# A change to a kernel

A Trainium2 kernel in Tile for eight cores. Each change is traced through the code before it is run; then its result is given, and at the end why.

## The inputs

From the reference program:

~~~python
D_MODEL = 1024
BATCH = 1
SEQ = 256
DEPTH = 2
MIX_WIDTH = D_MODEL
GMLP_WIDTH = MIX_WIDTH // 2
N_GMLP_HEADS = 8
GMLP_HEAD_DIM = GMLP_WIDTH // N_GMLP_HEADS
CHUNK = 128
DIFF_WIDTH = MIX_WIDTH - GMLP_WIDTH
N_DIFF_HEADS = 4
DIFF_V_DIM = DIFF_WIDTH // N_DIFF_HEADS
DIFF_HEAD_DIM = DIFF_V_DIM // 2
BLOCK_Q = 128
IN_WIDTH = 2 * GMLP_WIDTH + 3 * DIFF_WIDTH
D_FF = ((8 * D_MODEL // 3 + 127) // 128) * 128
N_EXPERTS = 8
TOP_K = 2
D_FF_EXPERT = D_FF
N_DENSE = (DEPTH + 1) // 2
N_MOE = DEPTH // 2
N_MOD = 6
EPS = 1e-6
kernel_name = "hybrid_gmlp_diffattn_moe_adaln"
_drawn_inputs = setup_float32
def setup_float32(seed: int = 0) -> dict:
    key = jax.random.key(0)
    ks = jax.random.split(key, 32)
    f32 = jnp.float32
    nrm = lambda k, shape, s: jax.random.normal(k, shape, f32) * s
    D = D_MODEL
    return {
        "x": nrm(ks[0], (BATCH, SEQ, D), 1.0),
        "c": nrm(ks[1], (BATCH, D), 1.0),
        "w_ada": nrm(ks[2], (DEPTH, D, N_MOD * D), 0.5 * D ** -0.5),
        "b_ada": nrm(ks[3], (DEPTH, N_MOD * D), 0.02),
        "norm1_g": 1.0 + nrm(ks[4], (DEPTH, D), 0.02),
        "norm2_g": 1.0 + nrm(ks[5], (DEPTH, D), 0.02),
        "w_in": nrm(ks[6], (DEPTH, D, IN_WIDTH), D ** -0.5),
        "w_out": nrm(ks[7], (DEPTH, MIX_WIDTH, D), MIX_WIDTH ** -0.5),
        "gmlp_vnorm_g": 1.0 + nrm(ks[8], (DEPTH, GMLP_WIDTH), 0.02),
        "gmlp_ws": nrm(ks[9], (DEPTH, N_GMLP_HEADS, CHUNK, CHUNK), CHUNK ** -0.5),
        "gmlp_bs": 1.0 + nrm(ks[10], (DEPTH, N_GMLP_HEADS, CHUNK), 0.1),
        "lam_q1": nrm(ks[11], (DEPTH, DIFF_HEAD_DIM), 0.1),
        "lam_k1": nrm(ks[12], (DEPTH, DIFF_HEAD_DIM), 0.1),
        "lam_q2": nrm(ks[13], (DEPTH, DIFF_HEAD_DIM), 0.1),
        "lam_k2": nrm(ks[14], (DEPTH, DIFF_HEAD_DIM), 0.1),
        "diff_subln_g": 1.0 + nrm(ks[15], (DEPTH, DIFF_V_DIM), 0.02),
        "ffn_w_gate": nrm(ks[16], (N_DENSE, D, D_FF), D ** -0.5),
        "ffn_w_up": nrm(ks[17], (N_DENSE, D, D_FF), D ** -0.5),
        "ffn_w_down": nrm(ks[18], (N_DENSE, D_FF, D), D_FF ** -0.5),
        "w_router": nrm(ks[19], (N_MOE, D, N_EXPERTS), D ** -0.5),
        "moe_w_gate": nrm(ks[20], (N_MOE, N_EXPERTS, D, D_FF_EXPERT), D ** -0.5),
        "moe_w_up": nrm(ks[21], (N_MOE, N_EXPERTS, D, D_FF_EXPERT), D ** -0.5),
        "moe_w_down": nrm(ks[22], (N_MOE, N_EXPERTS, D_FF_EXPERT, D), D_FF_EXPERT ** -0.5),
        "final_g": 1.0 + nrm(ks[23], (D,), 0.02),
    }
def setup_float32(seed=0):
    import zlib
    import numpy as np
    out = dict(_drawn_inputs(seed))
    spreads = {}
    factors = {'norm1_g': 7.039,
     'norm2_g': 3.762,
     'gmlp_vnorm_g': 8.0,
     'lam_q1': 4.446,
     'lam_k1': 4.929,
     'lam_q2': 6.103,
     'lam_k2': 5.383,
     'diff_subln_g': 25.076,
     'final_g': 8.525}
    for name, (base, spread) in spreads.items():
        noise = np.random.default_rng([zlib.crc32(name.encode()), seed]).standard_normal(out[name].shape)
        drawn = base * np.exp(spread * noise) if base else spread * noise
        out[name] = __import__('jax').numpy.asarray(drawn.astype(out[name].dtype))
    for name, factor in factors.items():
        out[name] = (out[name] * factor).astype(out[name].dtype)
    return out
def setup_inputs():
    return {k: jnp.asarray(v).astype(jnp.bfloat16) for k, v in setup_float32(0).items()}
~~~

## The kernel

This version passes the check below. Parts that the changes do not touch are left out, as marked.

~~~python
import math
from concourse import bass, mybir
F32 = mybir.dt.float32
F16 = mybir.dt.float16
BF = mybir.dt.bfloat16
I32 = mybir.dt.int32
ACT = mybir.ActivationFunctionType
ALU = mybir.AluOpType
AX = mybir.AxisListType
ALLC = ("core_a", "core_b", "hbm")
G = [list(range(8))]
EPS = 1e-6
XS = 1.0 / 16.0
HS = 1.0 / 16.0
GC = 2.0 * 0.7978845608028654 * 0.044715
CAP = 96
NF = 22
# ... lines 18 to 21 left out
        "w_out": (None, None, ALLC),
        "gmlp_ws": (None, ALLC, None, None),
        "gmlp_bs": (None, ALLC, None),
        "gmlp_vnorm_g": (None, ALLC),
        "final_g": (ALLC,),
        "ffn_w_gate": (None, None, ALLC),
        "ffn_w_up": (None, None, ALLC),
        "ffn_w_down": (None, ALLC, None),
        "w_router": (None, ALLC, None),
        "moe_w_gate": (None, ALLC, None, None),
        "moe_w_up": (None, ALLC, None, None),
        "moe_w_down": (None, ALLC, None, None),
    }
# ... lines 35 to 46 stand in the diff
            return cc, cc.sems[i], cc.remote_dma_broadcast_einops(dst, src, remote_sem=cc.sems[i], repeat=pattern), dst
        def a2a(cc, i, dst, src, pattern="R p S f -> S p R f"):
            return cc, cc.sems[i], cc.remote_dma_broadcast_einops(dst, src, remote_sem=cc.sems[i], rearrange=pattern), dst
        def arrive(h):
            cc, sem, inc, dst = h
# ... lines 52 to 64 stand in the diff
        vecs = T([64, 128], BF, "vecs")
        S.dma_start(out=vecs[32:44, :], in_=ins["b_ada"][:, :].rearrange("l (k p) -> (l k) p", p=128))
        S.dma_start(out=vecs[0:16, :], in_=ins["norm1_g"][:, :].rearrange("l (k p) -> (l k) p", p=128))
        x_nat = T([128, 2, 1024], BF, "x_nat", "hid1")
        S.dma_start(out=x_nat[:], in_=ins["x"][0].rearrange("(t p) d -> p t d", p=128))
        S.dma_start(out=vecs[16:32, :], in_=ins["norm2_g"][:, :].rearrange("l (k p) -> (l k) p", p=128))
        S.dma_start(out=vecs[44:46, :], in_=ins["diff_subln_g"][:, :])
        S.dma_start(out=vecs[46:48, 0:64], in_=ins["gmlp_vnorm_g"][:, :])
        ws = T([128, 2, 128], BF, "ws")
        lamv = T([128, 4, 2, 64], BF, "lamv", "qT")
        bsB = T([64, 2, 128], BF, "bsB")
        wr = T([128, 8], BF, "wr")
        fgB = T([128, 128], BF, "fgB")
        wada = [None, None]
        win = [None, None]
        wo = [None, None]
        def load_ada(l):
            wada[l] = T([128, 8, 768], BF, f"wada{l}", "wada")
            src = ins["w_ada"][l].rearrange("(p j) f -> p j f", j=8)
            for h in range(2):
                sl = slice(384 * h, 384 * h + 384)
                bulk(wada[l][:, :, sl], src[:, :, sl])
        def load_in(l):
            win[l] = T([128, 8, 512], BF, f"win{l}", "win")
            wv = ins["w_in"][l].rearrange("(k p) f -> p k f", p=128)
            bulk(win[l][:, :, 384:512], wv[:, :, bass.ds((spid // 2) * 128 + 1536, 128)])
            bulk(win[l][:, :, 256:384], wv[:, :, bass.ds((spid // 2) * 128 + 1024, 128)])
            bulk(win[l][:, :, 64:128], wv[:, :, bass.ds(spid * 64 + 512, 64)])
            bulk(win[l][:, :, 128:256], wv[:, :, bass.ds((spid // 2) * 128 + 2048, 128)])
            bulk(win[l][:, :, 0:64], wv[:, :, bass.ds(spid * 64, 64)])
        def load_out(l):
            wo[l] = (T([64, 8, 128], BF, f"woa{l}", "woa"), T([128, 4, 128], BF, f"wob{l}", "wob"))
            bulk(wo[l][0][:], ins["w_out"][l, 0:512].rearrange("(h p) f -> p h f", p=64))
            bulk(wo[l][1][:], ins["w_out"][l, 512:1024].rearrange("(h p) f -> p h f", p=128))
        fgu = T([128, 2, 8, 352], BF, "fgu")
        fg, fu = fgu[:, 0], fgu[:, 1]
        fd = T([128, 3, 1024], BF, "fd")
        mg = T([128, 8, NF * 128], BF, "mg")
        mu = T([128, 8, NF * 128], BF, "mu")
        def load_gu(f):
            sl = slice(f * 256, f * 256 + 256)
            for dst, n in ((mg, "moe_w_gate"), (mu, "moe_w_up")):
                for k in (0, 4):
# ... lines 108 to 120 stand in the diff
        V.memset(eps_c[:], EPS)
        ident_f = T([128, 128], F32, "ident_f")
        GP.memset(ident_f[:], 0.0)
        GP.affine_select(out=ident_f[:], in_=ident_f[:], compare_op=ALU.not_equal, fill=1.0, base=0, pattern=[[-1, 128]], channel_multiplier=1)
        ident_b = T([128, 128], BF, "ident_b")
# ... lines 126 to 133 stand in the diff
        iota_i = T([128, 3 * CAP], I32, "iota_i", "sq")
        GP.iota(iota_i[:], pattern=[[1, 3 * CAP]], base=1, channel_multiplier=0)
        iota = T([128, 3 * CAP], F32, "iota")
        V.tensor_copy(iota[:], iota_i[:])
        band = T([128, 384], BF, "band", "eva")
        GP.memset(band[:], 0.0)
        GP.affine_select(out=band[:], in_=band[:], compare_op=ALU.is_ge, fill=-1e30, base=128, pattern=[[-1, 384]], channel_multiplier=1)
        vpid = V.partition_id()
        maskb = T([128, 256], BF, "maskb")
        V.tensor_copy(maskb[:], band[:, bass.ds((1 - vpid % 2) * 128, 256)])
        ones8 = T([64, 128], F32, "ones8")
        V.memset(ones8[:], 0.125)
        sel8 = T([64, 8], F32, "sel8")
        V.tensor_reduce(out=sel8[:], in_=ident_f[0:64, 0:64].rearrange("p (r e) -> p e r", e=8), axis=AX.X, op=ALU.add)
        GP.dma_start(out=ws[:], in_=ins["gmlp_ws"][:, 0].rearrange("l t s -> t l s"))
        for i, n in enumerate(("lam_q1", "lam_k1", "lam_q2", "lam_k2")):
            GP.dma_start(out=lamv[:, i], in_=ins[n][:, :].unsqueeze(0).broadcast_to([128, 2, 64]))
        GP.dma_start(out=bsB[:], in_=ins["gmlp_bs"][:, 0, :].unsqueeze(0).broadcast_to([64, 2, 128]))
        GP.dma_start(out=wr[:], in_=ins["w_router"][0])
        GP.dma_start(out=fgB[:], in_=ins["final_g"][:].unsqueeze(0).broadcast_to([128, 128]))
        ps = PS((128, 64), BF)
        PE.transpose(ps[:, 0:48], vecs[0:48, :], ident_b[0:48, 0:48])
        vT = T([128, 64], F32, "vT")
        V.tensor_scalar(out=vT[:, 0:32], in0=ps[:, 0:32], scalar1=XS, scalar2=None, op0=ALU.mult)
        V.tensor_copy(vT[:, 32:46], ps[:, 32:46])
        V.tensor_copy(vT[0:64, 46:48], ps[0:64, 46:48])
        lam_init = [0.8 - 0.6 * math.exp(-0.3 * l) for l in range(2)]
        def sigmoid_neg(out, in_, scale=1.0, bias=None):
            if bias is None:
                S.activation(out, in_, ACT.Exp, scale=scale)
# ... lines 164 to 194 stand in the diff
            g1 = T([128, 8], F32, f"gs1_{l}")
            V.scalar_tensor_tensor(out=g1[:], in0=mf[:, 8:16], scalar=1.0, in1=vT[:, 8 * l : 8 * l + 8], op0=ALU.add, op1=ALU.mult)
            g2 = T([128, 8], F32, f"gs2_{l}")
            V.scalar_tensor_tensor(out=g2[:], in0=mf[:, 32:40], scalar=1.0, in1=vT[:, 16 + 8 * l : 24 + 8 * l], op0=ALU.add, op1=ALU.mult)
            h1 = T([128, 8], F16, f"shh1_{l}")
            V.tensor_copy(h1[:], mf[:, 0:8])
            h2 = T([128, 8], F16, f"shh2_{l}")
            V.tensor_copy(h2[:], mf[:, 24:32])
            ow = T([128, 5], F32, f"own{l}")
            V.tensor_copy(ow[:, 0:1], mf[:, bass.ds(vpid + 16, 1)])
            V.tensor_copy(ow[:, 1:2], mf[:, bass.ds(vpid + 40, 1)])
            V.tensor_copy(ow[:, 2:3], g1[:, bass.ds(vpid, 1)])
            V.tensor_copy(ow[:, 3:4], g2[:, bass.ds(vpid, 1)])
# ... lines 208 to 214 stand in the diff
        V.memset(eps_x[:], EPS * XS * XS)
        NX = 1024.0 / (XS * XS)
        xT = T([128, 8, 256], BF, "xT", "recv")
        ssq0 = T([128, 2], F32, "ssq0")
        sqj = T([128, 1024], F32, "sqj", "part")
        for t in range(2):
            ps = PS((128, 8, 128), BF)
            for k in range(8):
# ... lines 223 to 229 stand in the diff
        rsB = T([128, 256], F32, "rsB")
        rs_of(rsP[:], ssq0[:], NX, eps_x)
        ps = PS((128, 256))
        for t in range(2):
            diag = T([128, 128], F32, "diag", bufs=2)
            V.tensor_scalar(out=diag[:], in0=ident_f[:], scalar1=rsP[:, t : t + 1], scalar2=None, op0=ALU.mult)
            PE.matmul(ps[:, t * 128 : (t + 1) * 128], ones_f[:], diag[:], start=True, stop=True)
        V.tensor_copy(rsB[:], ps[:])
        modulation_use(0)
        xh = T([128, 8, 256], F16, "xh")
        xl = T([128, 8, 256], F16, "xl")
        for k in range(8):
            if k % 2:
# ... lines 243 to 255 stand in the diff
        V.tensor_tensor(out=nlam[:], in0=le[:, 1], in1=le[:, 0], op=ALU.subtract)
        for l in range(2):
            V.tensor_scalar(out=nlam[:, l : l + 1], in0=nlam[:, l : l + 1], scalar1=-lam_init[l], scalar2=None, op0=ALU.add)
            V.tensor_scalar(out=vT[:, 44 + l : 45 + l], in0=vT[:, 44 + l : 45 + l], scalar1=1.0 - lam_init[l], scalar2=None, op0=ALU.mult)
        wsT = T([128, 2, 128], BF, "wsT")
        for l in range(2):
            ps = PS((128, 128), BF)
            PE.transpose(ps[:], ws[:, l, :], ident_b[:])
            V.tensor_copy(wsT[:, l, :], ps[:])
            GP.affine_select(out=wsT[:, l, :], in_=wsT[:, l, :], compare_op=ALU.is_ge, fill=0.0, base=0, pattern=[[1, 128]], channel_multiplier=-1)
        eva = T([64, 8, 256], F16, "eva")
# ... lines 267 to 279 stand in the diff
            bps = PS((128, 8))
            for n, (a, b) in enumerate(((256, 384), (0, 64))):
                for k in range(8):
                    PE.matmul(bps[0 : b - a, n : n + 1], W[:, k, a:b], shh1[l][:, k : k + 1], start=k == 0, stop=k == 7)
            bq[l] = T([128, 2], F32, f"bq{l}")
            V.tensor_scalar(out=bq[l][:, 0:1], in0=bps[:, 0:1], scalar1=0.125, scalar2=None, op0=ALU.mult)
            V.tensor_copy(bq[l][0:64, 1:2], bps[0:64, 1:2])
            shB = T([128, 8, 128], F16, "shB", "t1", 2)
            V.tensor_copy(shB[:], shh1[l][:].unsqueeze(2).broadcast_to([128, 8, 128]))
            bn = PS((128, 192))
            for k in range(8):
                PE.matmul(bn[:], shB[:, k, :], W[:, k, 64:256], start=k == 0, stop=k == 7)
            bnat[l] = T([128, 192], F32, f"bnat{l}", "bnat")
            V.tensor_copy(bnat[l][:], bn[:])
        def mixer(l, hook):
            W = win[l]
# ... lines 296 to 335 stand in the diff
            gss = T([128, 2], F32, "gss")
            for t in range(2):
                S.activation(gt[:, t, :], gg[:, t, :], ACT.Square, accum_out=gss[:, t : t + 1])
            rs_of(gss[:], gss[:], 64.0, eps_c)
# ... lines 340 to 352 stand in the diff
                va = T([64, 2, 128], F32, "va")
                V.scalar_tensor_tensor(
                    out=va[:], in0=vmp[0:64, :].rearrange("p (c t) -> p c t", c=2), scalar=vT[0:64, 46 + l : 47 + l],
                    in1=bsB[:, l, :].unsqueeze(1).broadcast_to([64, 2, 128]), op0=ALU.mult, op1=ALU.add)
# ... lines 357 to 393 stand in the diff
        st = T([8, 520], F32, "st")
        stg = T([64, 520], F32, "stg")
        GP.memset(st[:], 0.0)
        wrf = T([128, 8], F32, "wrf")
        GP.tensor_copy(wrf[:], wr[:])
        def stats(router=False):
            sq = T([128, 256], F32, "sq")
# ... lines 401 to 407 stand in the diff
                ps = PS((8, 260))
                PE.matmul(ps[:, 0:256], wrf[:], xf[:], start=True, stop=True)
                S.copy(st[:, 256:512], ps[:, 0:256])
# ... lines 411 to 417 stand in the diff
                PE.matmul(ps[:, t : t + 1], stg[:, t * 128 : (t + 1) * 128], ones8[:, 0:1], start=True, stop=True)
            rs_of(rsP[:], ps[:], NX, eps_x)
        def send_norm(scol, lo, extra=None):
            with group([xh[:], stg[:]] + ([xl[:]] if lo else []) + ([extra[0]] if extra else []), 3 if lo or extra else 2) as cc:
# ... lines 422 to 428 stand in the diff
                    hs.append(bcast(cc, 2, xl[:], lw[:]))
                hs.append(bcast(cc, 1, stg[:, 0:n], st[:, 0:n], "R e t -> S (R e) t"))
                if extra:
# ... lines 432 to 472 stand in the diff
            sg = T([128, 256], F32, "sg", bufs=2)
            sigmoid_neg(sg[0:n], t1[0:n, 0], -1.0)
            V.tensor_tensor(out=t1[0:n, 1], in0=ps[0:n, 1], in1=rs2[0:n], op=ALU.mult)
            V.scalar_tensor_tensor(out=t1[0:n, 1], in0=t1[0:n, 1], scalar=bg[0:n, ft, 1:2], in1=t1[0:n, 0], op0=ALU.add, op1=ALU.mult)
            V.tensor_tensor(out=hid0[0:n, ft, :], in0=t1[0:n, 1], in1=sg[0:n], op=ALU.mult)
        part = T([128, 2, 8, 128], F16, "part")
# ... lines 479 to 484 stand in the diff
                for b in range(0, 8, 4):
                    ps = PS((128, 4, 128))
                    for i in range(4):
                        for ft, (o, n) in enumerate(FT):
# ... lines 489 to 500 stand in the diff
                PE.matmul(ps[:, t * 128 : (t + 1) * 128], ident_h[:], recv[:, t, r, :], start=r == 0, stop=r == 7)
        V.scalar_tensor_tensor(out=x_own[:], in0=ps[:], scalar=g2s[:], in1=x_own[:], op0=ALU.mult, op1=ALU.add)
        md_spec = [(0, 4, "md0"), (4, 5, "fgu"), (9, 3, "fd"), (12, 6, "wada"), (18, 4, "win")]
        mds = [T([128, n, 1024], BF, f"md{a}", tg) for a, n, tg in md_spec]
        for (a, n, _), t in zip(md_spec, mds):
            for o in range(n):
                f = a + o
                bulk(t[:, o], ins["moe_w_down"][0, 0, f * 128 : (f + 1) * 128])
        def mdf(ft):
# ... lines 510 to 531 stand in the diff
        V.tensor_copy(sth[:], stg[:, 512:513].broadcast_to([64, 128]))
        ps = PS((128, 8))
        PE.matmul(ps[:], sth[:], sel8[:], start=True, stop=True)
        V.tensor_copy(lgb[:], ps[:])
        ps = PS((128, 2, 8))
        for t in range(2):
            PE.matmul(ps[:, t, :], stg[:, 256 + t * 128 : 256 + (t + 1) * 128], sel8[:], start=True, stop=True)
        lg = T([128, 2, 8], F32, "lg")
        m8 = T([128, 2, 8], F32, "m8")
        lo = T([128, 2, 2], F32, "lo")
        for t in range(2):
            V.scalar_tensor_tensor(out=lg[:, t, :], in0=ps[:, t, :], scalar=rsP[:, t : t + 1], in1=lgb[:], op0=ALU.mult, op1=ALU.add)
            V.max(out=m8[:, t, :], in_=lg[:, t, :])
        mask = T([128, 2], F32, "mask")
        V.tensor_tensor(out=mask[:], in0=lg[:, :, bass.ds(vpid, 1)].rearrange("p t o -> p (t o)"), in1=m8[:, :, 1], op=ALU.is_ge)
        maskh = T([128, 2], BF, "maskh")
        V.tensor_copy(maskh[:], mask[:])
        pos = PS((128, 4))
        PE.matmul(pos[:, 0:1], upper[:], maskh[:, 0:1], start=True, stop=True)
        PE.matmul(pos[:, 1:2], upper[:], maskh[:, 1:2], start=True, stop=False)
        PE.matmul(pos[:, 1:2], ones_b[:], maskh[:, 0:1], start=False, stop=True)
        PE.matmul(pos[:, 2:3], ones_b[:], maskh[:, 0:1], start=True, stop=False)
        PE.matmul(pos[:, 2:3], ones_b[:], maskh[:, 1:2], start=False, stop=True)
        posm = T([128, 2], F32, "posm")
        V.tensor_tensor(out=posm[:], in0=pos[:, 0:2], in1=mask[:], op=ALU.mult)
        cnt = T([1, 1], I32, "cnt")
        V.tensor_copy(cnt[:], pos[0:1, 2:3])
        V.tensor_tensor(out=lo[:, :, 0], in0=lg[:, :, bass.ds(vpid, 1)].rearrange("p t o -> p (t o)"), in1=m8[:, :, 0], op=ALU.subtract)
        V.tensor_tensor(out=lo[:, :, 1], in0=m8[:, :, 1], in1=m8[:, :, 0], op=ALU.subtract)
        S.activation(lo[:], lo[:], ACT.Exp)
        gate = T([128, 2], F32, "gate")
        V.tensor_scalar(out=gate[:], in0=lo[:, :, 1], scalar1=1.0, scalar2=None, op0=ALU.add)
        V.reciprocal(gate[:], gate[:])
        V.tensor_tensor(out=gate[:], in0=gate[:], in1=lo[:, :, 0], op=ALU.mult)
        shsel = shf2[1]
        def expert(p):
            slots = iota[:, p * CAP : (p + 1) * CAP]
            Pr = T([128, 2, CAP], F16, "Pr")
            Pg = T([128, 2, CAP], F16, "Pg")
            for t in range(2):
                V.tensor_scalar(out=Pr[:, t, :], in0=slots, scalar1=posm[:, t : t + 1], scalar2=rsP[:, t : t + 1], op0=ALU.is_equal, op1=ALU.mult)
            hs = T([128, 8, CAP], F16, "hs")
            for k0 in range(0, 8, 4):
                ps = PS((128, 4, CAP))
# ... lines 576 to 578 left out
                V.tensor_tensor(out=hs[:, k0 : k0 + 4, :], in0=ps[:], in1=shsel[:, k0 : k0 + 4].unsqueeze(2).broadcast_to([128, 4, CAP]), op=ALU.add)
            for t in range(2):
                V.tensor_scalar(out=Pg[:, t, :], in0=slots, scalar1=posm[:, t : t + 1], scalar2=gate[:, t : t + 1], op0=ALU.is_equal, op1=ALU.mult)
            PgT = T([CAP, 256], F16, "PgT")
            ps = PS((128, 256), F16)
            for t in range(2):
                PE.transpose(ps[0:CAP, t * 128 : (t + 1) * 128], Pg[:, t, :], ident_h[:])
            V.tensor_copy(PgT[:], ps[0:CAP, :])
            hid = T([128, NF, CAP], F16, "hid", "hid1")
            for f in range(0, NF, 2):
                ps = PS((128, 2, 2, CAP))
                for j in range(2):
                    for i, w in enumerate((mg, mu)):
# ... lines 592 to 596 left out
                sigmoid_neg(sg[:], gl[:], -1.0)
                V.scalar_tensor_tensor(out=gl[:], in0=ps[:, 1], scalar=HS, in1=gl[:], op0=ALU.mult, op1=ALU.mult)
                V.tensor_tensor(out=hid[:, f : f + 2, :], in0=gl[:], in1=sg[:], op=ALU.mult)
            od = [PS((128, 512)) for _ in range(2)]
            for ft in range(NF):
                for h in range(2):
                    PE.matmul(od[h][0:CAP, :], hid[:, ft, :], mdf(ft)[:, h * 512 : (h + 1) * 512], start=ft == 0, stop=ft == NF - 1)
            osel = T([CAP, 1024], F16, "osel")
            V.tensor_copy(osel[:, 0:512], od[0][0:CAP, :])
            S.copy(osel[:, 512:1024], od[1][0:CAP, :])
            for t in range(2):
                for b in range(0, 8, 4):
                    ps = PS((128, 4, 128))
                    for i in range(4):
                        PE.matmul(ps[:, i, :], osel[:, (b + i) * 128 : (b + i + 1) * 128], PgT[:, t * 128 : (t + 1) * 128], start=True, stop=True)
                    dst = part[:, t, b : b + 4, :]
                    if p:
                        V.tensor_tensor(out=dst, in0=ps[:], in1=dst, op=ALU.add)
                    else:
                        (V.tensor_copy if b == 0 else S.copy)(dst, ps[:])
        dg2 = T([128, 128], F16, "dg2")
        V.tensor_scalar(out=dg2[:], in0=ident_f[:], scalar1=own[1][:, 1:2], scalar2=1.0 / HS, op0=ALU.mult, op1=ALU.mult)
        fgS = T([128, 128], F32, "fgS", "oo")
        V.tensor_scalar(out=fgS[:], in0=fgB[:], scalar1=XS, scalar2=None, op0=ALU.mult)
# ... lines 621 to 625 left out
        with group([recv[:]], 2) as cc:
            hs = [a2a(cc, t, recv[:, t], part[:, t]) for t in range(2)]
# ... lines 628 to 630 left out
        yg = T([128, 2, 8, 65], F32, "yg", "eva")
        ynh = yn[:].bitcast(F16)
        ygh = yg[:].bitcast(F16)
        o_sb = T([128, 2, 8, 128], BF, "o_sb", "xh")
        with group([yg[:]], 2) as cc:
            hs = []
            for t in range(2):
                fx = PS((128, 128))
# ... lines 639 to 641 left out
                fj = T([128, 128], F32, "diag", bufs=2)
                S.activation(fj[:], fx[:], ACT.Square, accum_out=yn[:, t, 64:65])
                V.tensor_tensor(out=ynh[:, t, 0:128], in0=fx[:], in1=fgS[:], op=ALU.mult)
                hs.append(bcast(cc, t, yg[:, t], yn[:, t]))
# ... lines 646 to 648 left out
        for t in range(2):
            V.tensor_reduce(out=fs[:, t : t + 1], in_=yg[:, t, :, 64], axis=AX.X, op=ALU.add)
            rs_of(fs[:, t : t + 1], fs[:, t : t + 1], NX, eps_x)
            src = ygh[:, t, :, 0:128]
            if t == 0:
                V.tensor_scalar(out=o_sb[:, t], in0=src, scalar1=fs[:, t : t + 1], scalar2=None, op0=ALU.mult)
            else:
                V.tensor_scalar(out=o_sb[:, t, 0:5], in0=src[:, 0:5], scalar1=fs[:, t : t + 1], scalar2=None, op0=ALU.mult)
                S.activation(o_sb[:, t, 5:8], src[:, 5:8], ACT.Copy, scale=fs[:, t : t + 1])
            SY.dma_start(out=outs[0][0, t * 128 : (t + 1) * 128, :], in_=o_sb[:, t].rearrange("p r d -> p (r d)"))
~~~

## The check

Each version is built for the chip and then run in the instruction-level simulator with its race detector on. The run must end, and the outputs must be finite and agree with the reference within bounds. A version can fail by a data race, a semaphore race, a deadlock, NaN or inf, wrong values, a read of memory that it has not written, or a refusal by the build. The simulator fills memory that was never written with NaN and refuses most reads of bytes that still belong to an earlier tile. Tile gives a tile its slot at its first write; tiles of one tag take their slots in the order in which the code first writes them, while other ready work may be reordered; a deadlock over slots is found when the kernel is built.

## Change 1, to the kernel above

~~~diff
--- before.py
+++ after.py
@@ -35,12 +35,16 @@
 def kernel(tc, ins, outs):
     nc = tc.nc
     V, S, PE, GP, SY = nc.vector, nc.scalar, nc.tensor, nc.gpsimd, nc.sync
-    with tc.sbuf_pool(name="sb", bufs=1) as sb, tc.psum_pool(name="ps", bufs=8) as pp:
+    with tc.sbuf_pool(name="sb", bufs=1) as sb, tc.psum_pool(name="ps", bufs=7) as pp, tc.manual_schedule(engines={mybir.EngineType.PE}):
         S.preload_act_table_set("natural_log_exp_and_others")
         def T(shape, dt, name, tag=None, bufs=None):
             return sb.tile(shape, dt, name=name, tag=tag or name, bufs=bufs or 1)
         def PS(shape=(128, 512), dt=F32):
             return pp.tile(list(shape), dt, name="ps", tag="ps")
+        dum = pp.tile([128, 4, 128], F32, name="dum", tag="dum", bufs=1)
+        def warm(n):
+            for _ in range(n):
+                PE.matmul(dum[:], ones_b[:], ones_b[:].unsqueeze(1).broadcast_to([128, 4, 128]), start=True, stop=True)
         def group(dsts, n):
             return tc.collective(replica_groups=G, shared_outs=[d for d in dsts], sems=n)
         def bcast(cc, i, dst, src, pattern="R p f -> S p R f"):
@@ -52,13 +56,18 @@
             cc.wait_inc(sem, inc, acquire=[dst])
         def dep(a, b):
             tc.add_manual_dep(a.ins, b.ins.name, mybir.DependencyInfo(mybir.DependencyClass.Sync, mybir.DependencyReason.DATA), reason="order")
-        issued = []
-        def bulk(out, in_, back=3):
-            d = SY.dma_start(out=out, in_=in_)
-            if len(issued) >= back:
-                dep(d, issued[-back])
-            issued.append(d)
-            return d
+        issued, queue = [], []
+        def bulk(out, in_):
+            queue.append((out, in_))
+        def release(n=None, after=None, back=3):
+            for i in range(len(queue) if n is None else n):
+                out, in_ = queue.pop(0)
+                d = SY.dma_start(out=out, in_=in_)
+                if len(issued) >= back:
+                    dep(d, issued[-back])
+                if i == 0 and after is not None:
+                    dep(d, after)
+                issued.append(d)
         spid = SY.partition_id()
         c_sb = T([128, 8], BF, "c_sb")
         SY.dma_start(out=c_sb[:], in_=ins["c"][0, :].rearrange("(p j) -> p j", j=8))
@@ -108,13 +117,17 @@
                     bulk(dst[:, k : k + 4, sl], ins[n][0, 0].rearrange("(k p) f -> p k f", p=128)[:, k : k + 4, sl])
         load_ada(0)
         load_in(0)
+        release(4)
         load_out(0)
+        load_ada(1)
         for d, n in ((fg, "ffn_w_gate"), (fu, "ffn_w_up")):
             for k in (0, 4):
                 bulk(d[:, k : k + 4], ins[n][0].rearrange("(k p) f -> p k f", p=128)[:, k : k + 4])
         bulk(fd[:, 0:2], ins["ffn_w_down"][0, 0:256].rearrange("(k p) f -> p k f", p=128))
         bulk(fd[0:96, 2], ins["ffn_w_down"][0, 256:352])
-        load_ada(1)
+        ones_b = T([128, 128], BF, "ones_b")
+        V.memset(ones_b[:], 1.0)
+        warm(30)
         ones_f = T([128, 128], F32, "ones_f")
         V.memset(ones_f[:], 1.0)
         eps_c = T([128, 1], F32, "eps_c")
@@ -126,8 +139,6 @@
         V.tensor_copy(ident_b[:], ident_f[:])
         ident_h = T([128, 128], F16, "ident_h")
         V.tensor_copy(ident_h[:], ident_f[:])
-        ones_b = T([128, 128], BF, "ones_b")
-        V.memset(ones_b[:], 1.0)
         upper = T([128, 128], BF, "upper")
         GP.memset(upper[:], 1.0)
         GP.affine_select(out=upper[:], in_=upper[:], compare_op=ALU.is_ge, fill=0.0, base=0, pattern=[[1, 128]], channel_multiplier=-1)
@@ -164,31 +175,30 @@
             else:
                 S.activation(out, in_, ACT.Exp, scale=scale, bias=bias)
             S.activation(out, out, ACT.Ln, bias=1.0)
-            S.activation(out, out, ACT.Exp, scale=-1.0)
+            return S.activation(out, out, ACT.Exp, scale=-1.0)
         def rs_of(out, ssq, n, eps):
             p = out.shape[0]
             S.activation(out, ssq, ACT.Ln, scale=1.0 / n, bias=eps[0:p, :])
             S.activation(out, out, ACT.Exp, scale=-0.5)
         sc0 = T([128, 8], F32, "sc0")
         V.tensor_scalar(out=sc0[:], in0=c_sb[:], scalar1=-40.0, scalar2=None, op0=ALU.max)
-        sigmoid_neg(sc0[:], sc0[:], -1.0)
+        sc_last = sigmoid_neg(sc0[:], sc0[:], -1.0)
         scT = T([128, 8], F16, "scT")
         V.tensor_tensor(out=scT[:], in0=sc0[:], in1=c_sb[:], op=ALU.mult)
         gs1, gs2, shh1, shh2, own, shf2, mods_sb, m_sb = [], [], [], [], [], [], [], []
         def order(a, b):
             tc.add_manual_dep(a.ins, b.ins.name, mybir.DependencyInfo(mybir.DependencyClass.NoSync, mybir.DependencyReason.DATA), reason="order")
-        def modulation(l, last=None):
+        def modulation(l):
             ps = PS((128, 8))
             for i in range(6):
                 for j in range(8):
-                    mm = PE.matmul(ps[:, i : i + 1], wada[l][:, j, i * 128 : (i + 1) * 128], scT[:, j : j + 1], start=j == 0, stop=j == 7)
-                    if last is not None:
-                        order(mm, last)
+                    PE.matmul(ps[:, i : i + 1], wada[l][:, j, i * 128 : (i + 1) * 128], scT[:, j : j + 1], start=j == 0, stop=j == 7)
             m = T([128, 6], F32, f"m{l}")
-            V.tensor_tensor(out=m[:], in0=ps[:, 0:6], in1=vT[:, 32 + 6 * l : 38 + 6 * l], op=ALU.add)
+            op = V.tensor_tensor(out=m[:], in0=ps[:, 0:6], in1=vT[:, 32 + 6 * l : 38 + 6 * l], op=ALU.add)
             mods = T([128, 8, 6], F32, f"mods{l}")
             mods_sb.append(mods)
             m_sb.append(m)
+            return op
         def modulation_use(l):
             mods = mods_sb[l]
             mf = mods[:].rearrange("p r i -> p (r i)")
@@ -208,7 +218,8 @@
             V.tensor_copy(ow[:, 4:5], mf[:, bass.ds(vpid + 24, 1)])
             gs1.append(g1), gs2.append(g2), shh1.append(h1), shh2.append(h2), own.append(ow)
             shf2.append(mf[:, 24:32])
-        modulation(0)
+        m0 = modulation(0)
+        release(11, m0)
         with group([mods_sb[0][:]], 1) as cc:
             arrive(bcast(cc, 0, mods_sb[0][:], m_sb[0][:]))
         eps_x = T([128, 1], F32, "eps_x")
@@ -223,7 +234,8 @@
                 PE.transpose(ps[:, k, :], x_nat[:, t, k * 128 : (k + 1) * 128], ident_b[:])
             (V.tensor_copy if t == 0 else S.copy)(xT[:, :, t * 128 : (t + 1) * 128], ps[:])
         for t in range(2):
-            S.activation(sqj[:], x_nat[:, t, :], ACT.Square, accum_out=ssq0[:, t : t + 1])
+            sqi = S.activation(sqj[:], x_nat[:, t, :], ACT.Square, accum_out=ssq0[:, t : t + 1])
+            order(sqi, sc_last)
         x_own = T([128, 256], F32, "x_own")
         V.tensor_copy(x_own[:], xT[:, bass.ds(vpid, 1), :].rearrange("p o t -> p (o t)"))
         rsP = T([128, 2], F32, "rsP")
@@ -243,13 +255,15 @@
                 S.activation(xh[:, k, :], xT[:, k, :], ACT.Copy, scale=gs1[0][:, k : k + 1])
             else:
                 V.tensor_scalar(out=xh[:, k, :], in0=xT[:, k, :], scalar1=gs1[0][:, k : k + 1], scalar2=None, op0=ALU.mult)
+        warm(6)
         for k in range(8):
-            V.scalar_tensor_tensor(out=xl[:, k, :], in0=xT[:, k, :], scalar=gs1[0][:, k : k + 1], in1=xh[:, k, :], op0=ALU.mult, op1=ALU.subtract)
+            xli = V.scalar_tensor_tensor(out=xl[:, k, :], in0=xT[:, k, :], scalar=gs1[0][:, k : k + 1], in1=xh[:, k, :], op0=ALU.mult, op1=ALU.subtract)
         lp = T([128, 2, 2, 64], F32, "lp", "kT")
         GP.tensor_tensor(out=lp[:, 0], in0=lamv[:, 0], in1=lamv[:, 1], op=ALU.mult)
         GP.tensor_tensor(out=lp[:, 1], in0=lamv[:, 2], in1=lamv[:, 3], op=ALU.mult)
         ls = T([128, 2, 2], F32, "ls")
-        V.tensor_reduce(out=ls[:], in_=lp[:], axis=AX.X, op=ALU.add)
+        lsi = V.tensor_reduce(out=ls[:], in_=lp[:], axis=AX.X, op=ALU.add)
+        order(lsi, xli)
         le = T([128, 2, 2], F32, "le")
         S.activation(le[:], ls[:], ACT.Exp)
         nlam = T([128, 2], F32, "nlam")
@@ -267,13 +281,13 @@
         evb = T([128, 8, 128], F16, "evb")
         qm = T([128, 2, 128], F32, "qm")
         GP.memset(qm[:], 0.0)
-        def gelu(out, x, tmp, clamp):
+        def gelu(out, x, tmp, clamp, eng=V):
             S.activation(tmp, x, ACT.Square)
             V.scalar_tensor_tensor(out=tmp, in0=tmp, scalar=1.0 / 0.044715, in1=x, op0=ALU.add, op1=ALU.mult)
             if clamp:
                 V.tensor_scalar(out=tmp, in0=tmp, scalar1=-40.0 / GC, scalar2=None, op0=ALU.max)
             sigmoid_neg(tmp, tmp, -GC)
-            V.tensor_tensor(out=out, in0=x, in1=tmp, op=ALU.mult)
+            eng.tensor_tensor(out=out, in0=x, in1=tmp, op=ALU.mult)
         bq, bnat = [None, None], [None, None]
         def mixer_bias(l):
             W = win[l]
@@ -296,40 +310,45 @@
             kp = PS((128, 256))
             qp = PS((128, 256))
             up = PS((128, 256))
-            sp = [PS((128, 256)) for _ in range(2)]
-            for i, src in enumerate((xh, xl)):
+            nat = [PS((128, 192)) for _ in range(2)]
+            def qk(i, src):
                 for k in range(8):
                     PE.matmul(kp[:], W[:, k, 384:512], src[:, k, :], start=i == 0 and k == 0, stop=i == 1 and k == 7)
                 for k in range(8):
                     PE.matmul(qp[:], W[:, k, 256:384], src[:, k, :], start=i == 0 and k == 0, stop=i == 1 and k == 7)
-            for m in range(2):
-                PE.matmul(sp[m][:], ident_b[:], maskb[:], start=True, stop=False)
+            qk(0, xh)
+            if l == 1:
+                norm_rs(True)
+            vb = T([128, 2, 128], F16, "vb")
+            gv = T([128, 2, 64], F32, "gv")
+            for t in range(2):
+                for k in range(8):
+                    PE.matmul(nat[t][:], xh[:, k, t * 128 : (t + 1) * 128], W[:, k, 64:256], start=k == 0, stop=k == 7)
+            if l == 0:
+                mixer_bias(0)
+            qk(1, xl)
+            for k in range(8):
+                PE.matmul(up[0:64, :], W[:, k, 0:64], xh[:, k, :], start=k == 0, stop=k == 7)
+            for t in range(2):
+                V.scalar_tensor_tensor(out=gv[:, t, :], in0=nat[t][:, 0:64], scalar=rsP[:, t : t + 1], in1=bnat[l][:, 0:64], op0=ALU.mult, op1=ALU.add)
             kT = T([128, 256], F32, "kT")
             V.tensor_tensor(out=kT[:], in0=kp[:], in1=rsB[:], op=ALU.mult)
             qT = T([128, 128], F32, "qT")
             qd = bass.ds((vpid % 2) * 128, 128)
             V.tensor_tensor(out=qT[:], in0=qp[:, qd], in1=rsB[:, qd], op=ALU.mult)
-            if l == 0:
-                mixer_bias(0)
             S.activation(qm[0:64, 0, :], qT[0:64, :], ACT.Identity, bias=bq[l][0:64, 0:1], scale=0.125)
             V.tensor_scalar(out=qm[64:128, 1, :], in0=qT[64:128, :], scalar1=0.125, scalar2=bq[l][64:128, 0:1], op0=ALU.mult, op1=ALU.add)
             mx = T([128, 2], F32, "mx")
             pe = T([128, 2, 256], F16, "pe")
             Z = T([128, 2], F32, "Z")
+            sp = [PS((128, 256)) for _ in range(2)]
+            for m in range(2):
+                PE.matmul(sp[m][:], ident_b[:], maskb[:], start=True, stop=False)
             for m in range(2):
                 PE.matmul(sp[m][:], qm[:, m, :], kT[:], start=False, stop=True)
                 V.tensor_reduce(out=mx[:, m : m + 1], in_=sp[m][:], axis=AX.X, op=ALU.max, negate=True)
                 S.activation(pe[:, m, :], sp[m][:], ACT.Exp, bias=mx[:, m : m + 1], accum_out=Z[:, m : m + 1])
-            vb = T([128, 2, 128], F16, "vb")
-            gv = T([128, 2, 64], F32, "gv")
-            for t in range(2):
-                ps = PS((128, 192))
-                for k in range(8):
-                    PE.matmul(ps[:], xh[:, k, t * 128 : (t + 1) * 128], W[:, k, 64:256], start=k == 0, stop=k == 7)
-                V.scalar_tensor_tensor(out=gv[:, t, :], in0=ps[:, 0:64], scalar=rsP[:, t : t + 1], in1=bnat[l][:, 0:64], op0=ALU.mult, op1=ALU.add)
-                V.scalar_tensor_tensor(out=vb[:, t, :], in0=ps[:, 64:192], scalar=rsP[:, t : t + 1], in1=bnat[l][:, 64:192], op0=ALU.mult, op1=ALU.add)
-            for k in range(8):
-                PE.matmul(up[0:64, :], W[:, k, 0:64], xh[:, k, :], start=k == 0, stop=k == 7)
+            hook()
             gg = T([128, 2, 64], F32, "gg")
             gt = T([128, 2, 64], F32, "gt")
             gelu(gg[:], gv[:], gt[:], True)
@@ -340,13 +359,36 @@
             vn = T([128, 2, 64], F16, "vn")
             for t in range(2):
                 V.tensor_scalar(out=vn[:, t, :], in0=gg[:, t, :], scalar1=gss[:, t : t + 1], scalar2=None, op0=ALU.mult)
+            u1 = T([64, 256], F32, "u1")
+            V.tensor_tensor(out=u1[:], in0=up[0:64, :], in1=rsB[0:64, :], op=ALU.mult)
+            GP.tensor_scalar(out=u1[:], in0=u1[:], scalar1=bq[l][0:64, 1:2], scalar2=-7.0, op0=ALU.add, op1=ALU.max)
+            u2 = T([64, 256], F32, "u2")
+            ut = T([64, 256], F32, "ut")
+            gelu(u2[:], u1[:], ut[:], False, GP)
             with group([eva[:], evb[:]], 2) as cc:
-                u1 = T([64, 256], F32, "u1")
-                V.tensor_tensor(out=u1[:], in0=up[0:64, :], in1=rsB[0:64, :], op=ALU.mult)
-                V.tensor_scalar(out=u1[:], in0=u1[:], scalar1=bq[l][0:64, 1:2], scalar2=-7.0, op0=ALU.add, op1=ALU.max)
-                u2 = T([64, 256], F32, "u2")
-                ut = T([64, 256], F32, "ut")
-                gelu(u2[:], u1[:], ut[:], False)
+                for t in range(2):
+                    V.scalar_tensor_tensor(out=vb[:, t, :], in0=nat[t][:, 64:192], scalar=rsP[:, t : t + 1], in1=bnat[l][:, 64:192], op0=ALU.mult, op1=ALU.add)
+                pT = T([128, 2, 2, 128], F16, "pT")
+                op = PS((128, 2, 128))
+                V.reciprocal(Z[:], Z[:])
+                V.tensor_tensor(out=Z[:, 1:2], in0=Z[:, 1:2], in1=nlam[:, l : l + 1], op=ALU.mult)
+                for m in range(2):
+                    tp = PS((128, 2, 128), F16)
+                    for t in range(2):
+                        PE.transpose(tp[:, t, :], pe[:, m, t * 128 : (t + 1) * 128], ident_h[:])
+                    (S.copy if m == 0 else V.tensor_copy)(pT[:, m], tp[:])
+                for m in range(2):
+                    for t in range(2):
+                        PE.matmul(op[:, m, :], pT[:, m, t, :], vb[:, t, :], start=t == 0, stop=t == 1)
+                o0 = T([128, 128], F32, "o0")
+                V.tensor_scalar(out=o0[:], in0=op[:, 0, :], scalar1=Z[:, 0:1], scalar2=None, op0=ALU.mult)
+                oo = T([128, 128], F32, "oo")
+                V.scalar_tensor_tensor(out=oo[:], in0=op[:, 1, :], scalar=Z[:, 1:2], in1=o0[:], op0=ALU.mult, op1=ALU.add)
+                oss = T([128, 1], F32, "oss")
+                S.activation(o0[:], oo[:], ACT.Square, accum_out=oss[:])
+                rs_of(oss[:], oss[:], 128.0, eps_c)
+                on = T([128, 128], F16, "on")
+                V.tensor_scalar(out=on[:], in0=oo[:], scalar1=oss[:], scalar2=None, op0=ALU.mult)
                 vmp = PS((128, 256))
                 for t in range(2):
                     PE.matmul(vmp[0:64, t * 128 : (t + 1) * 128], vn[:, t, :], wsT[:, l, :], start=True, stop=True)
@@ -357,37 +399,20 @@
                 pa = T([64, 256], F16, "pa")
                 V.tensor_tensor(out=pa[:], in0=va[:].rearrange("p c t -> p (c t)"), in1=u2[:], op=ALU.mult)
                 ha = bcast(cc, 0, eva[:], pa[:])
-                tp = PS((128, 2, 2, 128), F16)
-                pT = T([128, 2, 2, 128], F16, "pT")
-                op = PS((128, 2, 128))
-                for m in range(2):
-                    for t in range(2):
-                        PE.transpose(tp[:, m, t, :], pe[:, m, t * 128 : (t + 1) * 128], ident_h[:])
-                    (S.copy if m == 0 else V.tensor_copy)(pT[:, m], tp[:, m])
-                    for t in range(2):
-                        PE.matmul(op[:, m, :], pT[:, m, t, :], vb[:, t, :], start=t == 0, stop=t == 1)
-                V.reciprocal(Z[:], Z[:])
-                V.tensor_tensor(out=Z[:, 1:2], in0=Z[:, 1:2], in1=nlam[:, l : l + 1], op=ALU.mult)
-                o0 = T([128, 128], F32, "o0")
-                V.tensor_scalar(out=o0[:], in0=op[:, 0, :], scalar1=Z[:, 0:1], scalar2=None, op0=ALU.mult)
-                oo = T([128, 128], F32, "oo")
-                V.scalar_tensor_tensor(out=oo[:], in0=op[:, 1, :], scalar=Z[:, 1:2], in1=o0[:], op0=ALU.mult, op1=ALU.add)
-                oss = T([128, 1], F32, "oss")
-                S.activation(o0[:], oo[:], ACT.Square, accum_out=oss[:])
-                rs_of(oss[:], oss[:], 128.0, eps_c)
-                on = T([128, 128], F16, "on")
-                V.tensor_scalar(out=on[:], in0=oo[:], scalar1=oss[:], scalar2=None, op0=ALU.mult)
+                warm(4)
                 tp = PS((128, 128), F16)
                 PE.transpose(tp[:], on[:], ident_h[:])
                 pb = T([128, 128], F16, "pb")
-                V.tensor_scalar(out=pb[:], in0=tp[:], scalar1=vT[:, 44 + l : 45 + l], scalar2=None, op0=ALU.mult)
+                pbi = V.tensor_scalar(out=pb[:], in0=tp[:], scalar1=vT[:, 44 + l : 45 + l], scalar2=None, op0=ALU.mult)
                 hb = bcast(cc, 1, evb[:], pb[:])
                 arrive(ha)
                 arrive(hb)
+            release(2 if l == 0 else 3, pbi)
+            warm(2)
             yp = PS((128, 256))
             for h in range(8):
-                last = PE.matmul(yp[:], wo[l][0][:, h, :], eva[:, h, :], start=h == 0, stop=False)
-            hook(last)
+                PE.matmul(yp[:], wo[l][0][:, h, :], eva[:, h, :], start=h == 0, stop=False)
+            warm(3)
             for h in range(4):
                 PE.matmul(yp[:], wo[l][1][:, h, :], evb[:, 2 * h : 2 * h + 2, :], start=False, stop=h == 3)
             V.scalar_tensor_tensor(out=x_own[:], in0=yp[:], scalar=own[l][:, 0:1], in1=x_own[:], op0=ALU.mult, op1=ALU.add)
@@ -401,7 +426,7 @@
             S.activation(sq[:], x_own[:], ACT.Square)
             ps = PS((8, 256))
             PE.matmul(ps[:], ones_f[:, 0:8], sq[:], start=True, stop=True)
-            V.tensor_copy(st[:, 0:256], ps[:])
+            last = V.tensor_copy(st[:, 0:256], ps[:])
             if router:
                 xf = T([128, 256], F32, "xf", "u1")
                 V.tensor_scalar(out=xf[:], in0=x_own[:], scalar1=own[1][:, 3:4], scalar2=None, op0=ALU.mult)
@@ -411,7 +436,7 @@
                 ps = PS((8, 260))
                 PE.matmul(ps[:, 0:1], wrf[:], own[1][:, 4:5], start=True, stop=True)
                 S.copy(st[:, 512:513], ps[:, 0:1])
-            return 520 if router else 256
+            return (520 if router else 256), last
         def rs_col():
             ps = PS((128, 2))
             for t in range(2):
@@ -422,7 +447,7 @@
                 hi = T([128, 256], F16, "hi")
                 V.tensor_scalar(out=hi[:], in0=x_own[:], scalar1=scol, scalar2=None, op0=ALU.mult)
                 hs = [bcast(cc, 0, xh[:], hi[:])]
-                n = stats()
+                n, last = stats()
                 if lo:
                     lw = T([128, 256], F16, "lw")
                     V.scalar_tensor_tensor(out=lw[:], in0=x_own[:], scalar=scol, in1=hi[:], op0=ALU.mult, op1=ALU.subtract)
@@ -432,41 +457,44 @@
                     hs.append(bcast(cc, 2, extra[0], extra[1]))
                 for h in hs:
                     arrive(h)
+            return last
+        def norm_rs(col):
             ps = PS((128, 256))
             PE.matmul(ps[:], ones8[:], stg[:, 0:256], start=True, stop=True)
             rs_of(rsB[:], ps[:], NX, eps_x)
-            if lo:
+            if col:
                 rs_col()
         FT = [(0, 128), (128, 128), (256, 96)]
         bg = T([128, 3, 2], F32, "bg")
         GP.memset(bg[:], 0.0)
-        def ffn_bias(last):
+        def ffn_bias():
             bp = PS((128, 8))
             for ft, (o, n) in enumerate(FT):
                 for i, w in enumerate((fg, fu)):
                     for k in range(8):
-                        mm = PE.matmul(bp[0:n, 2 * ft + i : 2 * ft + i + 1], w[:, k, o : o + n], shh2[0][:, k : k + 1], start=k == 0, stop=k == 7)
-                        order(mm, last)
+                        PE.matmul(bp[0:n, 2 * ft + i : 2 * ft + i + 1], w[:, k, o : o + n], shh2[0][:, k : k + 1], start=k == 0, stop=k == 7)
             for ft, (o, n) in enumerate(FT):
                 V.tensor_copy(bg[0:n, ft, :], bp[0:n, 2 * ft : 2 * ft + 2])
             V.tensor_scalar(out=bg[:, :, 1], in0=bg[:, :, 1], scalar1=HS, scalar2=None, op0=ALU.mult)
-            modulation(1, last)
+            modulation(1)
         mixer(0, ffn_bias)
         load_in(1)
-        load_gu(0)
-        load_gu(1)
         load_out(1)
-        for f in range(2, NF // 2):
+        for f in range(NF // 2):
             load_gu(f)
-        send_norm(own[0][:, 3:4], False, (mods_sb[1][:], m_sb[1][:]))
+        last = send_norm(own[0][:, 3:4], False, (mods_sb[1][:], m_sb[1][:]))
+        release(10, last)
+        warm(6)
         rs2 = T([128, 256], F32, "rs2", "osel")
-        V.tensor_scalar(out=rs2[:], in0=rsB[:], scalar1=HS, scalar2=None, op0=ALU.mult)
         hid0 = T([128, 3, 256], F16, "hid0", "hs")
         for ft, (o, n) in enumerate(FT):
             ps = PS((128, 2, 256))
             for i, w in enumerate((fg, fu)):
                 for k in range(8):
                     PE.matmul(ps[0:n, i, :], w[:, k, o : o + n], xh[:, k, :], start=k == 0, stop=k == 7)
+            if ft == 0:
+                norm_rs(False)
+                V.tensor_scalar(out=rs2[:], in0=rsB[:], scalar1=HS, scalar2=None, op0=ALU.mult)
             t1 = T([128, 2, 256], F32, "t1", bufs=2)
             V.tensor_tensor(out=t1[0:n, 0], in0=ps[0:n, 0], in1=rsB[0:n], op=ALU.mult)
             V.tensor_scalar(out=t1[0:n, 0], in0=t1[0:n, 0], scalar1=bg[0:n, ft, 0:1], scalar2=-40.0, op0=ALU.add, op1=ALU.max)
@@ -479,6 +507,7 @@
         recv = T([128, 2, 8, 128], F16, "recv")
         g2s = T([128, 1], F32, "g2s")
         V.tensor_scalar(out=g2s[:], in0=own[0][:, 1:2], scalar1=1.0 / HS, scalar2=None, op0=ALU.mult)
+        warm(5)
         with group([recv[:]], 2) as cc:
             hs = []
             for t in range(2):
@@ -489,12 +518,14 @@
                             down = PE.matmul(
                                 ps[:, i, :], fd[0:n, ft, (b + i) * 128 : (b + i + 1) * 128], hid0[0:n, ft, t * 128 : (t + 1) * 128],
                                 start=ft == 0, stop=ft == 2)
-                    (V.tensor_copy if b == 0 else S.copy)(part[:, t, b : b + 4, :], ps[:])
+                    last = (V.tensor_copy if b == 0 else S.copy)(part[:, t, b : b + 4, :], ps[:])
                 hs.append(a2a(cc, t, recv[:, t], part[:, t]))
             for h in hs:
                 arrive(h)
+        release(3, last)
         modulation_use(1)
         mixer_bias(1)
+        warm(2)
         ps = PS((128, 256))
         for t in range(2):
             for r in range(8):
@@ -510,22 +541,26 @@
             for (a, n, _), t in zip(md_spec, mds):
                 if a <= ft < a + n:
                     return t[:, ft - a]
-        send_norm(own[1][:, 2:3], True)
-        mixer(1, lambda last: None)
+        last = send_norm(own[1][:, 2:3], True)
+        release(12, last)
+        warm(7)
+        mixer(1, lambda: warm(3))
         xn = T([128, 8, 256], F16, "xn", "xl")
         dg = T([128, 128], F32, "dg", "o0")
         V.tensor_scalar(out=dg[:], in0=ident_f[:], scalar1=own[1][:, 3:4], scalar2=None, op0=ALU.mult)
         with group([stg[:], xn[:]], 2) as cc:
-            n = stats(True)
+            n, _ = stats(True)
             h0 = bcast(cc, 0, stg[:, 0:n], st[:, 0:n], "R e t -> S (R e) t")
             ps = PS((128, 256))
             for t in range(2):
                 PE.matmul(ps[:, t * 128 : (t + 1) * 128], x_own[:, t * 128 : (t + 1) * 128], dg[:], start=True, stop=True)
             hn = T([128, 256], F16, "hi")
-            S.copy(hn[:], ps[:])
+            last = S.copy(hn[:], ps[:])
             h1 = bcast(cc, 1, xn[:], hn[:])
             arrive(h0)
             arrive(h1)
+        release(None, last)
+        warm(6)
         rs_col()
         lgb = T([128, 8], F32, "lgb")
         sth = T([64, 128], F32, "sth")
~~~

### Trace

**Step 1. Hunks in order.**
- Header: `ps` goes from 8 to 7 bufs, PE gets a manual schedule, and tile `dum` (one bank) and `warm(n)` appear.
- `bulk` now only queues. `release` issues the SY DMAs, with an optional dependency.
- Loads: `release(4)`, `load_ada(1)` moved up, `ones_b` moved up, `warm(30)`.
- `sigmoid_neg` and `modulation` return instructions, and `modulation` loses its `last` orders. `release(11, m0)` is added.
- Orders `sqi`/`sc_last` and `lsi`/`xli`; `warm(6)`.
- `gelu` takes an engine.
- Mixer: new tiles `nat`; `qk`, `norm_rs`, `mixer_bias(0)`, `hook`, `u1`/`u2`, `vb` and the attention tail move; `tp` is split in two.
- `stats` and `send_norm` return `last`, and `norm_rs` is split off.
- Later: `ffn_bias()` without orders, `release` calls of 2, 10, 3, 12, 3 and None, more `warm`, and `norm_rs(False)` inside FFN ft 0.

**Step 2. PSUM space and `dum`.** Each PSUM tile is padded to a bank. 7 `ps` plus 1 `dum` is 8 banks of 2 KiB, all that the Trainium skill's PSUM page gives. `dum` is [128, 4, 128] F32, 2048 bytes, one bank with 512 columns. The operands are `ones_b[:]` and its broadcast [128, 4, 128], both BF. `V.memset(ones_b[:], 1.0)` now precedes `warm(30)`, so no unwritten bytes are read. `dum` is never read, and only PE writes it.

Could a warm matmul spoil an open accumulation? `warm(3)` runs between `yp` h=7 and the `wo[l][1]` matmuls. The skill's PSUM page says that `first_mm` clears bits only in the bank of its own output. `dum` owns its bank, so `yp` keeps its bits.

**Step 3. The DMA queue counted.** Before `release(4)` the queue holds ada0 (2) and win0 (5), 7 in all; after it 3 remain. Then woa/wob 2, ada1 2, fg/fu 4, fd 2: 13. `release(11, m0)` takes win0's last 3, wo 2, ada1 2, fgu 4. The 2 fd pieces remain, and mixer 0 takes them with `release(2 if l == 0 else 3, pbi)`: queue 0. All of win0 is therefore written before `mixer(0)`, fgu before `ffn_bias`, and fd before the down matmuls.

Second batch: win1 5, wo1 2. `load_gu` shows two tensors by k in (0, 4), so 4 per f, 44 for 11 trips: 51. `release(10, last)` takes win1, wo1 and 3 gu, leaving 41. `release(3, last)` leaves 38. `mixer_bias(1)` reads win1, already issued. The md pieces 4+5+3+6+4 = 22 give 60. `release(12)` leaves 48, mixer 1 leaves 45 (23 gu, 22 md), and `release(None, last)` evaluates `len(queue)` once, 45, and empties it. `expert` follows, so every mg, mu and md byte has a writer first.

**Step 4. Shared weight tags.** Does `wada1`, created before `modulation(0)` reads `wada0`, take the slot too early? Its slot comes at its first write, inside `release(11, m0)`, after those reads in the code. Likewise `md18` (tag `win`) is first written after mixer 1 has read win1, and `md12` after `modulation(1)`. win1 is written after mixer 0. wo1 goes out after mixer 0's `yp`.

Can a dependency close a cycle? `dep(d, after)` makes the DMA wait on m0, which needs wada0, vT and scT only; wada0 came from `release(4)`. pbi needs win0 and earlier data, not fd. The first `send_norm`'s `last` needs x_own. The FFN's `last` needs fd, which is already issued. The `back` dependency points to an older DMA. All point backward.

**Step 5. PSUM slots with PE in program order.** l=0 first writes: kp, qp, nat0, nat1, bps, bn, up: seven. sp0 needs one freed: bps goes after the `bq` copies, bn after the `bnat` copy. Both are V work whose inputs are earlier PE results. kp and qp go after kT and qT, which need rsB only. l=1: kp, qp, norm ps, `rs_col` ps, nat0, nat1, up: seven again, with the two norm tiles freed by `rs_of`.

At the hook, nat0, nat1 and up may be held, as may sp0 and sp1 until V and S have read them, when bp and modulation ps need banks. Then tp, tp, op, vmp, tp, yp. nat frees at `vb`, which needs rsP and bnat and no later PE result. up frees at `u1`. In the expert, two `od` plus the rotating ps stay below seven. No waiter holds a bank that its own release needs. Whether the unseen conditional around `expert` suits the manual schedule is in omitted lines.

**Step 6. Mixer values.** kp opens with `start=i == 0 and k == 0` in `qk(0, xh)` and closes in `qk(1, xl)`; everything between writes other tiles, so the partial sums survive. The `op` groups are sequential: m=0 closes before m=1 starts in the same bank, and the clear touches bits, not data. Each `tp` is [128, 2, 128] F16, copied to `pT[:, m]`, the same shape. The transposes have 128 two-byte columns starting on 4-byte boundaries, so the pairs align.

**Step 7. Normalisation moved.** Which rsB and rsP are read? Mixer 0 uses the initial ones. FFN: `norm_rs(False)` is traced after ft 0's matmuls but before `t1` and before `rs2` is used. Mixer 1: `norm_rs(True)` precedes gv, kT, u1 and vb. Is `stg` overwritten between send and read? The intervening FFN group shares only `recv`; the next group on `stg` comes later in the code, after that read.

**Step 8. GpSimd operands.** `GP.tensor_scalar(out=u1[:], ...)` reads u1 and bq, both SBUF F32; the PSUM read of `up` stays on V. `eng.tensor_tensor(out=out, in0=x, in1=tmp)` has u1, ut and u2 in SBUF. The skill says that GpSimd has no PSUM access, and none is asked. For different Q7 cores, each instruction keeps its partitions 0 to 63, and the producers are on other engines, with tracked waits.

**Step 9. Orders and returns.** `order(sqi, sc_last)` and `order(lsi, xli)` point to earlier instructions on S and V. lp holds tag `kT` until lsi; kT comes later, and xl needs no kT. `n, last = stats()` and `n, _ = stats(True)` match the new tuple. `ffn_bias()` takes no argument and `hook()` passes none. It reads shh2[0], fgu and wada1, all written. `modulation(1)` produces m1 before the `send_norm` that uses it as `extra`.

**Step 10. Weighing.** No fault is found on the printed lines. The riskiest new access is the early-created `wada1` sharing wada0's slot, closed by its first write lying in `release(11, m0)` after `modulation(0)`. Next is the seven-bank peak at `up`, closed by the V copies that free bps and bn. What remains is a slot deadlock under the fixed PE order, or in the unseen conditional. The forecast is a pass.

Verdict before the run: it passes the check (chance of passing: 82 in 100).

### Result

The version passed the check.

## Why change 1 passed

A near version read memory that it had not written, or went out of bounds:

~~~text
concourse.bass_interp.WorkerFailure: Worker process crashed during simulation: 1 (exit code 1), 2 (exit code 1), 3 (exit code 1), 4 (exit code 1), 5 (exit code 1), 6 (exit code 1), 7 (exit code 1), 8 (exit code 1)
Worker 1 raised RuntimeError: Attempt to read data for sbuf tensor fgu_121 (id: 14) accessed memory that's uninitialized
(The other workers' errors are in this exception's `raised`, and on stderr.)
~~~

From that version to this one:

~~~diff
--- before.py
+++ after.py
@@ -220,5 +220,5 @@
             shf2.append(mf[:, 24:32])
         m0 = modulation(0)
-        release(9, m0)
+        release(11, m0)
         with group([mods_sb[0][:]], 1) as cc:
             arrive(bcast(cc, 0, mods_sb[0][:], m_sb[0][:]))
@@ -408,5 +408,5 @@
                 arrive(ha)
                 arrive(hb)
-            release(3, pbi)
+            release(2 if l == 0 else 3, pbi)
             warm(2)
             yp = PS((128, 256))
~~~

The easiest break was a queue count. A queued load writes nothing until `release` pops it, and code order decides who sees the write.

Before `release(11, m0)` the queue holds 3 `win0` pieces, 2 of `wo`, 2 of `wada1`, 4 of `fgu` (`fg` twice, then `fu` twice) and 2 of `fd`. Eleven pops end exactly after the second `fu` piece. The next release, `release(2 if l == 0 else 3, pbi)`, stands after `hook()`. In mixer 0 the hook is `ffn_bias`, which reads both `fg` and `fu`, so all four `fgu` pieces must be out by then.

The near version had `release(9, m0)`. Nine pops stop after the two `fg` pieces, and `release(3, pbi)` issued both `fu` pieces and one `fd` piece only after `ffn_bias` had been traced. Its matmuls on `fu` therefore had no earlier writer to depend on, and the simulator refused bytes of `fgu_121` as uninitialized. The message names the tensor but no reader; `ffn_bias` is the only code that reads `fu` before `release(3, pbi)`, since the FFN's own matmuls on `fu` come after that release.

The new second count fits the first: 13 − 11 leaves 2. Three pops there would reach an empty list (not run). The deciding rule comes from the code, with the message in support.

On a chip. No chip run of this version is shown, and a pass in the simulator leaves that open.

The trace in hindsight. The forecast was right. Step 3 decided it: it recounted 13 queued pieces, gave eleven to `release(11, m0)` and put `fgu` before `ffn_bias`, the very point that the near version broke. Step 10 ranked `wada1` as riskiest, although it rests on the same release.

Step 8 is false in "the producers are on other engines": `u1` is last written by `GP.tensor_scalar` and then read by the `GP.tensor_tensor` that writes `u2`. Both start at partition 0 and cover 64 partitions, so each core reads only what it wrote itself.

Step 7 is false in "The intervening FFN group": the group on `recv` comes after `norm_rs(False)` has read `stg`, and no group stands between either `send_norm` and the `norm_rs` that reads its `stg`. Its conclusion that `stg` is not overwritten holds.

Step 5's expert bank count rested partly on left-out lines, as did the doubt about the conditional. The pass settles both, and the slot-deadlock doubt, for the build.

To carry over. When loads are queued and later issued by count, list the queue piece by piece at each release and check that every piece read by a later call, a hook included, is popped before that call in code order.
